# Earlier start of the first w_in product, later GpSimd side work, flat window sums and an earlier first query take in the pooling input stage

A Trainium2 kernel in raw Bass, reviewed for correctness before it was run.

## The reference

~~~python
import math
import jax
import jax.numpy as jnp
from jax import lax
import numpy as np
D_MODEL = 1024
BATCH = 1
SEQ = 1024
DEPTH = 2
DEC_BATCH = 8
DEC_SEQ = 8
PAST_LEN = 4096
PAGE_SIZE = 128
HEAD_DIM = 64
NSA_HEADS = 12
NSA_KV_HEADS = 2
NSA_GROUP = NSA_HEADS // NSA_KV_HEADS
NSA_WIDTH = NSA_HEADS * HEAD_DIM
NSA_KV_WIDTH = NSA_KV_HEADS * HEAD_DIM
CMP_BLOCK = 64
CMP_HIDDEN = 128
SLC_BLOCK = CMP_BLOCK
SLC_TOPN = 16
WINDOW = 512
Q_CHUNK = 64
FORCED_SCORE = 1e4
XATTN_HEADS = 4
XATTN_WIDTH = XATTN_HEADS * HEAD_DIM
N_MEM = 256
POOL_WINDOWS = (2, 4, 8, 16)
POOL_GROUPS = len(POOL_WINDOWS)
POOL_GROUP_DIM = 192
POOL_WIDTH = POOL_GROUPS * POOL_GROUP_DIM
POOL_STATE = max(POOL_WINDOWS) - 1
MIX_WIDTH = NSA_WIDTH + XATTN_WIDTH
NSA_IN_WIDTH = NSA_WIDTH + 6 * NSA_KV_WIDTH + 3 * NSA_HEADS + XATTN_WIDTH
POOL_IN_WIDTH = POOL_WIDTH + XATTN_WIDTH
D_FF = 2816
CONV_WIDTH = 3
REL_BUCKETS = 32
REL_MAX_DIST = 128
N_NSA_LAYERS = (DEPTH + 1) // 2
N_POOL_LAYERS = DEPTH // 2
EPS = 1e-6
NEG_INF = -1e30
kernel_name = 'nsa_pool_hybrid_decode_step'
def rmsnorm(x, g):
    xf = x.astype(jnp.float32)
    y = xf * lax.rsqrt(jnp.mean(xf * xf, axis=-1, keepdims=True) + EPS)
    return (y * g.astype(jnp.float32)).astype(x.dtype)
def rel_bucket(dist):
    n = jnp.maximum(dist, 0)
    max_exact = REL_BUCKETS // 2
    nf = jnp.maximum(n, 1).astype(jnp.float32)
    large = max_exact + (jnp.log(nf / max_exact) / math.log(REL_MAX_DIST / max_exact)
                         * (REL_BUCKETS - max_exact)).astype(jnp.int32)
    large = jnp.minimum(large, REL_BUCKETS - 1)
    return jnp.where(n < max_exact, n, large)
def masked_softmax(logits, mask):
    p = jax.nn.softmax(jnp.where(mask, logits, NEG_INF), axis=-1)
    return jnp.where(mask, p, 0.0)
def compress(rows, pos, w1, b1, w2, b2):
    b, lc, g, dh = rows.shape
    blk = rows.reshape(b, lc // CMP_BLOCK, CMP_BLOCK, g, dh) + pos[None, None, :, None, :]
    h = jax.nn.gelu(jnp.einsum('bclgd,ldh->bcgh', blk, w1) + b1)
    return jnp.einsum('bcgh,hd->bcgd', h, w2) + b2
def nsa_sources(full, k_gain, cmp_params):
    cpos, cw1, cb1, cw2, cb2 = cmp_params
    b, l, _, g, dh = full.shape
    nc = l // CMP_BLOCK
    rc = full[:, :nc * CMP_BLOCK]
    kc = rmsnorm(compress(rc[:, :, 0], cpos[0], cw1[0], cb1[0], cw2[0], cb2[0]), k_gain)
    vc = compress(rc[:, :, 1], cpos[1], cw1[1], cb1[1], cw2[1], cb2[1])
    c_end = jnp.arange(nc, dtype=jnp.int32) * CMP_BLOCK + (CMP_BLOCK - 1)
    nb = -(-l // SLC_BLOCK)
    sel = jnp.pad(full[:, :, 2:4], ((0, 0), (0, nb * SLC_BLOCK - l), (0, 0), (0, 0), (0, 0)))
    sel = sel.reshape(b, nb, SLC_BLOCK, 2, g, dh)
    return kc, vc, c_end, sel[:, :, :, 0], sel[:, :, :, 1]
def nsa_attend(q, q_pos, gates, kc, vc, c_end, ks_blk, vs_blk, kw, vw, kw_pos, rel_bias):
    b, nq, g, r, dh = q.shape
    scale = dh ** -0.5
    nb = ks_blk.shape[1]
    nc = kc.shape[1]
    d_c = q_pos[:, None] - c_end[None, :]
    bias_c = rel_bias[rel_bucket(d_c)].transpose(2, 0, 1).reshape(g, r, nq, nc)
    l_c = jnp.einsum('bqgrd,bcgd->bgrqc', q, kc).astype(jnp.float32) * scale + bias_c
    p_c = masked_softmax(l_c, d_c >= 0)
    o_c = jnp.einsum('bgrqc,bcgd->bqgrd', p_c.astype(vc.dtype), vc)
    blk = jnp.arange(nb, dtype=jnp.int32)[None, :]
    cur = (q_pos // SLC_BLOCK)[:, None]
    valid = blk * SLC_BLOCK <= q_pos[:, None]
    forced = (blk == 0) | (blk == cur) | (blk == cur - 1)
    imp = jnp.pad(p_c.sum(axis=2), ((0, 0), (0, 0), (0, 0), (0, nb - nc)))
    score = jnp.where(valid, jnp.where(forced, FORCED_SCORE, imp), -1.0)
    top_val, top_idx = lax.top_k(score, min(SLC_TOPN, nb))
    n_sel = top_idx.shape[-1]
    bi = jnp.arange(b)[:, None, None, None]
    gi = jnp.arange(g)[None, :, None, None]
    k_sel = ks_blk.transpose(0, 3, 1, 2, 4)[bi, gi, top_idx]
    v_sel = vs_blk.transpose(0, 3, 1, 2, 4)[bi, gi, top_idx]
    pos_sel = top_idx[..., None] * SLC_BLOCK + jnp.arange(SLC_BLOCK, dtype=jnp.int32)
    d_s = q_pos[None, None, :, None, None] - pos_sel
    m_s = ((d_s >= 0) & (top_val >= 0.0)[..., None]).reshape(b, g, 1, nq, n_sel * SLC_BLOCK)
    rb = rel_bias.reshape(REL_BUCKETS, g, r)
    bias_s = jnp.moveaxis(rb[rel_bucket(d_s), gi[..., None]], -1, 2).reshape(b, g, r, nq, n_sel * SLC_BLOCK)
    l_s = jnp.einsum('bqgrd,bgqkld->bgrqkl', q, k_sel).astype(jnp.float32)
    l_s = l_s.reshape(b, g, r, nq, n_sel * SLC_BLOCK) * scale + bias_s
    p_s = masked_softmax(l_s, m_s)
    o_s = jnp.einsum('bgrqn,bgqnd->bqgrd', p_s.astype(v_sel.dtype),
                     v_sel.reshape(b, g, nq, n_sel * SLC_BLOCK, dh))
    d_w = q_pos[:, None] - kw_pos[None, :]
    m_w = (d_w >= 0) & (d_w <= WINDOW) & (kw_pos >= 0)[None, :]
    bias_w = rel_bias[rel_bucket(d_w)].transpose(2, 0, 1).reshape(g, r, nq, kw_pos.shape[0])
    l_w = jnp.einsum('bqgrd,bwgd->bgrqw', q, kw).astype(jnp.float32) * scale + bias_w
    p_w = masked_softmax(l_w, m_w)
    o_w = jnp.einsum('bgrqw,bwgd->bqgrd', p_w.astype(vw.dtype), vw)
    o = gates[..., 0:1] * o_c + gates[..., 1:2] * o_s + gates[..., 2:3] * o_w
    return o.reshape(b, nq, g * r * dh)
def nsa_mix(z, q_gain, k_gain, cmp_params, rel_bias, past_rows, win_buf):
    b, l, _ = z.shape
    o1 = NSA_WIDTH + 6 * NSA_KV_WIDTH
    q = rmsnorm(z[..., :NSA_WIDTH].reshape(b, l, NSA_HEADS, HEAD_DIM), q_gain)
    q = q.reshape(b, l, NSA_KV_HEADS, NSA_GROUP, HEAD_DIM)
    kv = z[..., NSA_WIDTH:o1].reshape(b, l, 6, NSA_KV_HEADS, HEAD_DIM)
    gates = jax.nn.sigmoid(z[..., o1:o1 + 3 * NSA_HEADS]).reshape(b, l, NSA_KV_HEADS, NSA_GROUP, 3)
    k_slc = rmsnorm(kv[:, :, 2], k_gain)
    k_win = rmsnorm(kv[:, :, 4], k_gain)
    new_rows = jnp.stack([kv[:, :, 0], kv[:, :, 1], k_slc, kv[:, :, 3]], axis=2)
    win_rows = jnp.stack([k_win, kv[:, :, 5]], axis=2)
    if past_rows is None:
        pos0 = 0
        full = new_rows
    else:
        pos0 = past_rows.shape[1]
        full = jnp.concatenate([past_rows, new_rows], axis=1)
    kc, vc, c_end, ks_blk, vs_blk = nsa_sources(full, k_gain, cmp_params)
    if win_buf is None:
        win_pad = jnp.pad(win_rows, ((0, 0), (WINDOW, 0), (0, 0), (0, 0), (0, 0)))
        def chunk(i):
            s0 = i * Q_CHUNK
            qc = lax.dynamic_slice_in_dim(q, s0, Q_CHUNK, axis=1)
            gc = lax.dynamic_slice_in_dim(gates, s0, Q_CHUNK, axis=1)
            wc = lax.dynamic_slice_in_dim(win_pad, s0, WINDOW + Q_CHUNK, axis=1)
            q_pos = s0 + jnp.arange(Q_CHUNK, dtype=jnp.int32)
            kw_pos = s0 - WINDOW + jnp.arange(WINDOW + Q_CHUNK, dtype=jnp.int32)
            return nsa_attend(qc, q_pos, gc, kc, vc, c_end, ks_blk, vs_blk,
                              wc[:, :, 0], wc[:, :, 1], kw_pos, rel_bias)
        outs = lax.map(chunk, jnp.arange(l // Q_CHUNK, dtype=jnp.int32))
        out = outs.transpose(1, 0, 2, 3).reshape(b, l, NSA_WIDTH)
        new_win = win_rows[:, -min(WINDOW, l):]
    else:
        wb = win_buf.shape[1]
        wall = jnp.concatenate([win_buf, win_rows], axis=1)
        q_pos = pos0 + jnp.arange(l, dtype=jnp.int32)
        kw_pos = pos0 - wb + jnp.arange(wb + l, dtype=jnp.int32)
        out = nsa_attend(q, q_pos, gates, kc, vc, c_end, ks_blk, vs_blk,
                         wall[:, :, 0], wall[:, :, 1], kw_pos, rel_bias)
        new_win = wall[:, -wb:]
    return out, new_rows, new_win
def pool_mix(u, pos0, prev, w_grp, scale):
    b, l, _ = u.shape
    ext = jnp.concatenate([prev, u], axis=1).astype(jnp.float32)
    cs = jnp.cumsum(jnp.pad(ext, ((0, 0), (1, 0), (0, 0))), axis=1)
    pos = pos0 + jnp.arange(l, dtype=jnp.int32)
    e0 = POOL_STATE + 1
    outs = []
    for gidx, w in enumerate(POOL_WINDOWS):
        sl = slice(gidx * POOL_GROUP_DIM, (gidx + 1) * POOL_GROUP_DIM)
        s = cs[:, e0:e0 + l, sl] - cs[:, e0 - w:e0 - w + l, sl]
        cnt = jnp.minimum(w, pos + 1).astype(jnp.float32)[None, :, None]
        outs.append(s / cnt)
    pooled = (jnp.concatenate(outs, axis=-1) - u.astype(jnp.float32)).astype(u.dtype)
    mixed = jnp.einsum('blgc,gcd->blgd', pooled.reshape(b, l, POOL_GROUPS, POOL_GROUP_DIM), w_grp)
    return mixed.reshape(b, l, POOL_WIDTH) * scale, ext[:, -POOL_STATE:].astype(u.dtype)
def memory_kv(mem, g_mem, w_mem_kv, xk_gain):
    b, m, _ = mem.shape
    kv = (rmsnorm(mem, g_mem) @ w_mem_kv).reshape(b, m, 2, XATTN_HEADS, HEAD_DIM)
    return jnp.stack([rmsnorm(kv[:, :, 0], xk_gain), kv[:, :, 1]], axis=2)
def memory_attend(zq, xq_gain, mkv):
    b, l, _ = zq.shape
    q = rmsnorm(zq.reshape(b, l, XATTN_HEADS, HEAD_DIM), xq_gain)
    logits = jnp.einsum('blhd,bmhd->bhlm', q, mkv[:, :, 0]).astype(jnp.float32) * HEAD_DIM ** -0.5
    p = jax.nn.softmax(logits, axis=-1).astype(mkv.dtype)
    return jnp.einsum('bhlm,bmhd->blhd', p, mkv[:, :, 1]).reshape(b, l, XATTN_WIDTH)
def conv_ffn(h, prev, w_up, conv_w, conv_b, w_down):
    l = h.shape[1]
    u = h @ w_up
    ext = jnp.concatenate([prev, u], axis=1)
    y = conv_b + sum(conv_w[k] * ext[:, k:k + l] for k in range(CONV_WIDTH))
    a, v = jnp.split(y, 2, axis=-1)
    return (jax.nn.silu(a) * v) @ w_down, ext[:, -(CONV_WIDTH - 1):]
def setup_inputs(seed: int = 0) -> dict:
    key = jax.random.key(seed)
    keys = iter(jax.random.split(key, 48))
    def nrm(shape, scale):
        return jax.random.normal(next(keys), shape, jnp.float32) * scale
    n_pages = PAST_LEN // PAGE_SIZE
    n_used = DEC_BATCH * n_pages
    n_phys = n_used + (n_used + 3) // 4
    wb = min(WINDOW, PAST_LEN)
    page_table = jax.random.permutation(next(keys), n_phys)[:n_used].reshape(DEC_BATCH, n_pages).astype(jnp.int32)
    return {
        'x_prompt': nrm((BATCH, SEQ, D_MODEL), 1.0),
        'x_sample': nrm((DEC_BATCH, DEC_SEQ, D_MODEL), 1.0),
        'cache_nsa_kv': nrm((N_NSA_LAYERS, n_phys, PAGE_SIZE, 4, NSA_KV_HEADS, HEAD_DIM), 1.0),
        'cache_nsa_win': nrm((N_NSA_LAYERS, DEC_BATCH, wb, 2, NSA_KV_HEADS, HEAD_DIM), 1.0),
        'cache_mem_kv': nrm((DEPTH, DEC_BATCH, N_MEM, 2, XATTN_HEADS, HEAD_DIM), 1.0),
        'state_pool': nrm((N_POOL_LAYERS, DEC_BATCH, POOL_STATE, POOL_WIDTH), 1.0),
        'state_ffn_conv': nrm((DEPTH, DEC_BATCH, CONV_WIDTH - 1, 2 * D_FF), 1.0),
        'page_table': page_table,
        'mem_prompt': nrm((BATCH, N_MEM, D_MODEL), 1.0),
        'rel_bias': nrm((REL_BUCKETS, NSA_HEADS), 0.5),
        'g_mix': 1.0 + nrm((DEPTH, D_MODEL), 0.05),
        'g_mem': 1.0 + nrm((DEPTH, D_MODEL), 0.05),
        'g_ffn': 1.0 + nrm((DEPTH, D_MODEL), 0.05),
        'w_in_nsa': nrm((N_NSA_LAYERS, D_MODEL, NSA_IN_WIDTH), D_MODEL ** -0.5),
        'q_gain_nsa': 1.0 + nrm((N_NSA_LAYERS, HEAD_DIM), 0.05),
        'k_gain_nsa': 1.0 + nrm((N_NSA_LAYERS, HEAD_DIM), 0.05),
        'cmp_pos': nrm((N_NSA_LAYERS, 2, CMP_BLOCK, HEAD_DIM), 0.1),
        'cmp_w1': nrm((N_NSA_LAYERS, 2, CMP_BLOCK, HEAD_DIM, CMP_HIDDEN), (CMP_BLOCK * HEAD_DIM) ** -0.5),
        'cmp_b1': nrm((N_NSA_LAYERS, 2, CMP_HIDDEN), 0.01),
        'cmp_w2': nrm((N_NSA_LAYERS, 2, CMP_HIDDEN, HEAD_DIM), CMP_HIDDEN ** -0.5),
        'cmp_b2': nrm((N_NSA_LAYERS, 2, HEAD_DIM), 0.01),
        'w_in_pool': nrm((N_POOL_LAYERS, D_MODEL, POOL_IN_WIDTH), D_MODEL ** -0.5),
        'w_pool_grp': nrm((N_POOL_LAYERS, POOL_GROUPS, POOL_GROUP_DIM, POOL_GROUP_DIM), POOL_GROUP_DIM ** -0.5),
        'pool_scale': 1.0 + nrm((N_POOL_LAYERS, POOL_WIDTH), 0.05),
        'w_mem_kv': nrm((DEPTH, D_MODEL, 2 * XATTN_WIDTH), D_MODEL ** -0.5),
        'xq_gain': 1.0 + nrm((DEPTH, HEAD_DIM), 0.05),
        'xk_gain': 1.0 + nrm((DEPTH, HEAD_DIM), 0.05),
        'w_out': nrm((DEPTH, MIX_WIDTH, D_MODEL), MIX_WIDTH ** -0.5),
        'w_up': nrm((DEPTH, D_MODEL, 2 * D_FF), D_MODEL ** -0.5),
        'conv_w': nrm((DEPTH, CONV_WIDTH, 2 * D_FF), CONV_WIDTH ** -0.5),
        'conv_b': nrm((DEPTH, 2 * D_FF), 0.01),
        'w_down': nrm((DEPTH, D_FF, D_MODEL), D_FF ** -0.5),
    }
def reference(x_prompt, x_sample, cache_nsa_kv, cache_nsa_win, cache_mem_kv, state_pool, state_ffn_conv,
              page_table, mem_prompt, rel_bias, g_mix, g_mem, g_ffn, w_in_nsa, q_gain_nsa, k_gain_nsa,
              cmp_pos, cmp_w1, cmp_b1, cmp_w2, cmp_b2, w_in_pool, w_pool_grp, pool_scale, w_mem_kv,
              xq_gain, xk_gain, w_out, w_up, conv_w, conv_b, w_down):
    n_pages = page_table.shape[1]
    past_len = n_pages * PAGE_SIZE
    yp, ys = x_prompt, x_sample
    bp, bs = yp.shape[0], ys.shape[0]
    nsa_kv_p, nsa_kv_s, nsa_win_p, nsa_win_s = [], [], [], []
    mem_kv_p, pool_p, pool_s, conv_p, conv_s = [], [], [], [], []
    for i in range(DEPTH):
        j = i // 2
        xn_p = rmsnorm(yp, g_mix[i])
        xn_s = rmsnorm(ys, g_mix[i])
        mkv_p = memory_kv(mem_prompt, g_mem[i], w_mem_kv[i], xk_gain[i])
        mkv_s = cache_mem_kv[i]
        mem_kv_p.append(mkv_p)
        if i % 2 == 0:
            zp = xn_p @ w_in_nsa[j]
            zs = xn_s @ w_in_nsa[j]
            cmp_params = (cmp_pos[j], cmp_w1[j], cmp_b1[j], cmp_w2[j], cmp_b2[j])
            past_rows = cache_nsa_kv[j, page_table].reshape(bs, past_len, 4, NSA_KV_HEADS, HEAD_DIM)
            mix_p, rows_p, win_p = nsa_mix(zp, q_gain_nsa[j], k_gain_nsa[j], cmp_params, rel_bias, None, None)
            mix_s, rows_s, win_s = nsa_mix(zs, q_gain_nsa[j], k_gain_nsa[j], cmp_params, rel_bias,
                                           past_rows, cache_nsa_win[j])
            nsa_kv_p.append(rows_p)
            nsa_kv_s.append(rows_s)
            nsa_win_p.append(win_p)
            nsa_win_s.append(win_s)
        else:
            zp = xn_p @ w_in_pool[j]
            zs = xn_s @ w_in_pool[j]
            mix_p, st_p = pool_mix(zp[..., :POOL_WIDTH], 0, jnp.zeros((bp, POOL_STATE, POOL_WIDTH), zp.dtype),
                                   w_pool_grp[j], pool_scale[j])
            mix_s, st_s = pool_mix(zs[..., :POOL_WIDTH], past_len, state_pool[j], w_pool_grp[j], pool_scale[j])
            pool_p.append(st_p)
            pool_s.append(st_s)
        att_p = memory_attend(zp[..., -XATTN_WIDTH:], xq_gain[i], mkv_p)
        att_s = memory_attend(zs[..., -XATTN_WIDTH:], xq_gain[i], mkv_s)
        yp = yp + jnp.concatenate([mix_p, att_p], axis=-1) @ w_out[i]
        ys = ys + jnp.concatenate([mix_s, att_s], axis=-1) @ w_out[i]
        f_p, c_p = conv_ffn(rmsnorm(yp, g_ffn[i]), jnp.zeros((bp, CONV_WIDTH - 1, 2 * D_FF), yp.dtype),
                            w_up[i], conv_w[i], conv_b[i], w_down[i])
        f_s, c_s = conv_ffn(rmsnorm(ys, g_ffn[i]), state_ffn_conv[i], w_up[i], conv_w[i], conv_b[i], w_down[i])
        yp = yp + f_p
        ys = ys + f_s
        conv_p.append(c_p)
        conv_s.append(c_s)
    return (yp, ys, jnp.stack(nsa_kv_p), jnp.stack(nsa_kv_s), jnp.stack(nsa_win_p), jnp.stack(nsa_win_s),
            jnp.stack(mem_kv_p), jnp.stack(pool_p), jnp.stack(pool_s), jnp.stack(conv_p), jnp.stack(conv_s))
_drawn_inputs = setup_inputs
def setup_inputs(seed=0):
    import zlib
    import numpy as np
    out = dict(_drawn_inputs(seed))
    spreads = {}
    factors = {'q_gain_nsa': 8.0, 'cmp_b1': 8.0, 'cmp_b2': 8.0, 'xq_gain': 8.0, 'conv_b': 5.962}
    for name, (base, spread) in spreads.items():
        noise = np.random.default_rng([zlib.crc32(name.encode()), seed]).standard_normal(out[name].shape)
        drawn = base * np.exp(spread * noise) if base else spread * noise
        out[name] = jnp.asarray(drawn.astype(out[name].dtype))
    for name, factor in factors.items():
        out[name] = (out[name] * factor).astype(out[name].dtype)
    return out
~~~

## The kernel before

This version passed the check below.

Parts that the change does not touch are left out, as marked.

~~~python
from contextlib import ExitStack
import math
import numpy as np
import concourse.bass as bass
from concourse import mybir
F32 = mybir.dt.float32
F32R = mybir.dt.float32r
I32 = mybir.dt.int32
ALU = mybir.AluOpType
ACT = mybir.ActivationFunctionType
X = mybir.AxisListType.X
P = 128
D_MODEL = 1024
KC = D_MODEL // P
SEQ = 1024
B, L = 8, 8
TS = B * L
TE = SEQ + TS
T = TE + 4
QT = SEQ // P
PAST = 4096
PAGE = 128
PAGES = PAST // PAGE
HD = 64
G, R = 2, 6
H = G * R
ROWS = H * L
GR = R * L
CB = 64
L2 = CB // 2
NCP = SEQ // CB
NCS = PAST // CB
NBS = NCS + 1
WINDOW = 512
XH = 4
NMEM = 256
DFF = 2816
FC = DFF // P
PARTS = (6, 6, 5, 5)
PG = 192
NPC = 6
POOLW = (2, 4, 8, 16)
PST = 15
BUCKETS = 32
RW = 384
NEG = -1e30
FORCED = 1e4
SCALE = HD ** -0.5
LOWEST = -3e38
TAIL = P + L
NT = ((0, 512), (512, 512), (1024, T - 1024))
CUTS = 3
CUT = T // CUTS
Z_Q, Z_KS, Z_KW, Z_XQ, Z_KC, Z_VC, Z_VS, Z_VW, Z_GATE = 0, 6, 7, 8, 10, 11, 12, 13, 14
NZ = 15
NORMED = 10
WHOLE = NORMED + 2
# ... lines 58 to 79 left out
class Kernel:
# ... lines 81 to 85 left out
    def sb(self, ctx, name, shape, dtype=F32):
        self.made += 1
        t = ctx.enter_context(self.nc.sbuf_tensor(f"{name}_{self.made}", shape, dtype))
        self.at[t.name] = self.nc.sbuf_base - 4 * math.prod(shape[1:])
        return t
    def retire(self, sems):
        for s in self.cleared:
            self.nc.release_semaphore(s)
# ... lines 94 to 96 left out
    def sem(self, ctx, name):
# ... lines 98 to 101 left out
        self.sems.append(self.nc.alloc_semaphore(f"{name}_{self.made}"))
# ... lines 103 to 106 left out
LOOKUP = 32
# ... lines 108 to 144 left out
def bias_views(k, area):
    flat = area[:, :, :, :].rearrange("p a b n -> p (a b n)")
    used = [0]
    def take(shape):
        n = math.prod(shape)
        used[0] += n
# ... lines 151 to 297 left out
def project(k, name, w, w_src, n, terms, make_tokens, read, following=(), late_load=None):
    cols = len(terms) * P
    with ExitStack() as ctx:
# ... lines 301 to 305 left out
        def _(sp):
            def late():
                if late_load:
                    tokens.wait_ready(sp)
                    sp.dma_start(late_load[0][:], late_load[1].rearrange("k p t -> p k t")).then_inc(late_loaded, 16)
            if w.fetched:
# ... lines 312 to 317 left out
        def _(pool):
            w.start_pool(pool)
            rest_of_pairs(pool, n, lambda m, j, s: w.part(k, pool, m, j, s, cols), w.parted)
            w.part_next(k, pool, n, following)
        @block.tensor
        def _(pe):
            w.start_pe(pe)
            def multiply(m, j, s):
                ready = (lambda i: tokens.wait_chunk(pe, i)) if isinstance(m, int) and m == 0 else None
                pe.wait_ge(taken, m + 1)
                w.multiply(pe, m, s, terms, cut_set(k, s), ready)
            pairs(pe, n, multiply, lambda: None)
        @block.scalar
        def _(act):
            tokens.act(act)
        @block.vector
        def _(dve):
            dve.sem_inc(taken, 2)
            tokens.dve(dve)
            if late_load:
                dve.wait_ge(late_loaded, 16)
            def take(m, j, s):
                w.wait_product(dve, m)
                read(dve, m, s).then_inc(taken, 1)
            pairs(dve, n, take)
    w.finish_stage(n, following)
def first_stage(k, ctx, w, x, x_loaded, parts, z, gain):
    nc, c = k.nc, k.cst
    HALF = KC // 2
# ... lines 347 to 349 left out
    top = NZ * T // 8 * 8 - 2 * wide
    def cut(t, at, shape):
        n = math.prod(shape)
        flat = t[:, :, :].rearrange("p a n -> p (a n)")[:, at:at + n]
        return flat.rearrange("p (a b) -> p a b", a=shape[0])
    def over(t, at, name, shape, kind):
        return nc.alloc_sbuf_tensor_at(name, [P, *shape], kind, offset=k.at[t.name] + 4 * at)
    w_high = [cut(parts[0], 0, (KC, 4 * P)), over(z, top, "mem_weights_high1", (KC, 4 * P), F32R)]
    w_low = [cut(parts[0], wide, (KC, 4 * P)), over(z, top + wide, "mem_weights_low1", (KC, 4 * P), F32R)]
    mem_high = [cut(parts[1], 0, (KC, NMEM)), over(z, top - tokens_n, "memory_high1", (KC, NMEM), F32R)]
    mem_low = [cut(parts[1], tokens_n, (KC, NMEM)), over(z, top - 2 * tokens_n, "memory_low1", (KC, NMEM), F32R)]
    mem_w = over(parts[1], 2 * tokens_n, "mem_weights", (KC, 4 * P), F32)
    mem = cut(z, top - 3 * tokens_n, (KC, NMEM))
    sq_b = cut(z, 0, (HALF, NMEM))
# ... lines 364 to 374 left out
    row_ready = k.sem(ctx, "bias_row_product")
    row_copied = k.sem(ctx, "bias_row_copied")
    mem_loaded = [k.sem(ctx, f"memory_loaded{h}") for h in range(2)]
    early_loaded = k.sem(ctx, "early_constants_loaded")
# ... lines 379 to 394 left out
    taken = k.sem(ctx, "w_in0_taken")
    tokens = Scaled(k, ctx, x, parts, gain, (z[:, NZ - 2:NZ, :], x[:, 0, :]), x_loaded)
    terms = [(P, parts[0][:, kk, :], parts[1][:, kk, :]) for kk in range(KC)]
    block = ctx.enter_context(nc.Block())
    total = k.ps[:, 4, NMEM:2 * NMEM]
    total_by_token = k.ps[:, 5, NMEM:NMEM + 2]
    row_bank = k.ps[0:H, 3, 0:RW]
    def half(h):
        return slice(h * HALF, (h + 1) * HALF)
    def keys_bank(layer, ch):
        return k.ps[:, 4 * layer + ch, 0:NMEM]
# ... lines 406 to 410 left out
    def _(sp):
# ... lines 412 to 416 left out
        for h in range(2):
            sp.dma_start(mem_w[:, half(h), :], k.ins["w_mem"][0][:, half(h), :]).then_inc(w_loaded[h], 16)
        late = [name for name in COMMON if name not in EARLY]
        for i in range(KC // 2 - 1):
            sp.dma_start(x[:, 2 * i:2 * i + 2, :], k.ins["x"][2 * i:2 * i + 2].rearrange("k p t -> p k t")).then_inc(x_loaded[i], 16)
        for name in late:
            sp.dma_start(c[name][:], k.ins[name]).then_inc(late_loaded, 16)
        for name in TABLES:
# ... lines 425 to 433 left out
        for layer in range(2):
            sp.wait_ge(written, layer + 1)
            sp.dma_start(k.outs["mem_k"][layer], k.mem_k[:, layer, :, :]).then_inc(stored, 16)
            sp.dma_start(k.outs["mem_v"][layer], k.mem_v[:, layer, :, :]).then_inc(stored, 16)
        sp.wait_ge(late_loaded, 16 * len(late))
        sp.wait_ge(k.row_stored, 16)
        sp.wait_ge(stored, 64)
    @block.gpsimd
    def _(pool):
# ... lines 443 to 447 left out
        pairs(pool, NZ, lambda m, j, s: w.part(k, pool, m, j, s, cols))
        tokens.wait_summed(pool)
        pool.memset(z[:, 0:NZ, TE:T], 0.0)
    @block.tensor
    def _(pe):
# ... lines 453 to 463 left out
        def products(layer, i):
            if i % HALF == 0:
                pe.wait_ge(w_split[i // HALF], layer + 1)
            pe.wait_ge(mem_split, layer * KC + i + 1)
            wh, wl, mh, ml = (t[layer][:, i, :] for t in (w_high, w_low, mem_high, mem_low))
            for ch in range(2):
                at = slice(ch * P, (ch + 1) * P)
                for n, (a, b) in enumerate(((wh, mh), (wh, ml), (wl, mh))):
                    pe.matmul(keys_bank(layer, ch), a[:, at], b, start=i == 0 and n == 0, stop=i == KC - 1 and n == 2)
            for mt in range(2):
                at = slice(mt * P, (mt + 1) * P)
                for n, (a, b) in enumerate(((mh, wh), (mh, wl), (ml, wh))):
                    last = pe.matmul(values_bank(layer, mt), a[:, at], b[:, 2 * P:4 * P], start=i == 0 and n == 0, stop=i == KC - 1 and n == 2)
            if i == KC - 1:
                last.then_inc(multiplied, 1)
        def key_sums(layer):
            pe.wait_ge(keys_squared, layer + 1)
            pe.matmul(keys_total(layer), c["halves"][:, :], raw_sq[layer], start=True, stop=True).then_inc(keys_summed, 1)
        for i in range(KC):
            products(0, i)
        pe.wait_ge(rooted, 1)
        for i in range(KC):
            if i == KC - 2:
                key_sums(0)
                pe.wait_ge(tables_loaded, 16 * len(TABLES))
                pe.matmul(row_bank, c["relx"], c["onehot"], start=True, stop=True).then_inc(row_ready, 1)
            products(1, i)
        pe.wait_ge(keys_rooted, 1)
        pe.wait_ge(row_copied, 1)
        def multiply(m, j, s):
            ready = (lambda i: tokens.wait_chunk(pe, i)) if isinstance(m, int) and m == 0 else None
            pe.wait_ge(taken, m + 1)
            w.multiply(pe, m, s, terms, cut_set(k, s), ready)
            if isinstance(m, int) and m == 0:
                key_sums(1)
        def sums():
            pe.wait_ge(taken, 3)
            pe.wait_ge(keys_rooted, 2)
            tokens.pe(pe)
        pairs(pe, NZ, multiply, sums)
    @block.scalar
    def _(act):
        act.wait_ge(early_loaded, 16 * len(EARLY))
        def squares(h):
            act.wait_ge(mem_loaded[h], 16)
            act.activation(sq[h][:, :, :], mem[:, half(h), :], ACT.Square).then_inc(squared, 1)
        def round_memory(layer, h):
            for i in range(h * HALF, (h + 1) * HALF):
                act.activation(mem_high[layer][:, i, :], mem[:, i, :], ACT.Copy, scale=c["g_mem"][:, layer, i:i + 1]).then_inc(mem_rounded, 1)
        def round_weights(layer, h):
            act.wait_ge(w_loaded[2 * layer + h], 16)
            act.activation(w_high[layer][:, half(h), :], mem_w[:, half(h), :], ACT.Copy).then_inc(w_rounded, 1)
        def square_keys(layer):
            act.wait_ge(scaled, layer + 1)
            act.activation(raw_sq[layer], k.mem_k[:, layer, :, :], ACT.Square).then_inc(keys_squared, 1)
        def root_keys(layer):
            act.wait_ge(keys_summed, layer + 1)
            act.activation(key_rms[layer].rearrange("p a n -> p (a n)"), keys_total(layer), ACT.Sqrt, bias=c["norm_bias"][:, Z_KS:Z_KS + 1],
                           scale=c["norm_scale"][:, Z_KS:Z_KS + 1]).then_inc(keys_rooted, 1)
        squares(0)
        round_memory(0, 0)
        squares(1)
        round_memory(0, 1)
# ... lines 527 to 538 left out
        def between(i):
            if i == KC - 2:
                root_keys(0)
                act.wait_ge(row_copied, 1)
                act.dma_start(bass.AP(k.row_dram.tensor, 0, [[RW, H], [H * RW, P], [1, RW]]),
                              row[:, :].rearrange("h (o n) -> h o n", o=1).broadcast_to([H, P, RW])).then_inc(k.row_stored, 16)
            if i == KC - 1:
                square_keys(1)
            if i == KC + 1:
                root_keys(1)
        tokens.act(act, between)
    @block.vector
    def _(dve):
# ... lines 552 to 588 left out
        def between(i):
            if i == KC - 3:
                dve.wait_ge(row_ready, 1)
                dve.tensor_copy(row[:, :], row_bank).then_inc(row_copied, 1)
            if i == KC - 1:
                scale(1)
                finish(0)
        tokens.dve(dve, between)
        def take(m, j, s):
            w.wait_product(dve, m)
            for zm, r, banks in with_banks(k, s, z[:, m, :], tokens.rms):
                if isinstance(m, int) and m < 2:
                    last = dve.tensor_copy(zm, banks)
# ... lines 602 to 604 left out
        def scale_first():
            finish(1)
            tokens.invert(dve)
            for m in range(2):
                dve.tensor_tensor(z[:, m, 0:TE], z[:, m, 0:TE], tokens.rms[:, 0:TE], ALU.mult)
        pairs(dve, NZ, take, scale_first)
    w.finish_stage(NZ, ())
def front(k, z, zs, spare, comp_k, comp_v, w1, gates):
    nc, c = k.nc, k.cst
    HN = 2 * NORMED
    CHUNKS = [(t * P, min(P, T - t * P)) for t in range(-(-T // P))]
    NCH = len(CHUNKS)
    OWN = NCP // 2
    QP = PAGES * 2 * G
    QO = OWN * 2 * G
    WIDE = QP + QO
    FROM = Z_KS * 2, (Z_KW + 1) * 2
    names = COMPRESSION + ["head_spread"]
    QB = 4
    units = [(m, a, cols) for m in range(NORMED) for a, cols in NT]
    SPREAD_IN = 15
# ... lines 626 to 908 left out
def prompt_attention(k, z, gates, area, comp_k, comp_v, mix):
    nc, c = k.nc, k.cst
    WK = WINDOW + P
    CUTW = 3 * P
    NEAR = 2 * P
    SMALL = 4 * P
    RING = 3
    PERIODS = [(i, x) for i in range(R) for x in range(QT // 2)]
    NP = len(PERIODS)
    PHASES = 6
    units = [(i, t) for i, x in PERIODS for t in (x, QT - 1 - x)]
    UN = len(units)
    with ExitStack() as ctx:
# ... lines 922 to 955 left out
        def window(u):
# ... lines 957 to 959 left out
            return win_large[:, s, :, :] if s < RING - 1 else third_win
        def widths(u):
            w = (units[u][1] + 1) * P
            return w, w if u % 2 == 0 else WK
# ... lines 964 to 974 left out
        NGR = len(groups)
        NB = -(-NGR // 2)
# ... lines 977 to 1077 left out
        def _(dve):
# ... lines 1079 to 1083 left out
            def far(h, n):
                return k.near_bias[:, h, 0:1].broadcast_to([P, n])
            def take(dst, src, bias, u, which, x):
                return dve.tensor_tensor_reduce(dst, src, bias, 1.0, LOWEST, ALU.add, ALU.max, mx[:, slot(u), which, x:x + 1])
            def causal(u, at, dst, g, branch):
# ... lines 1089 to 1095 left out
            def blocks(u, at, g, col):
                i, t = units[u]
                return take(lc[:, slot(u), g, :], bank(at, g)[:, col:col + NCP], k.block_bias[:, i + g * R, 16 - 2 * t:32 - 2 * t], u, g * 3 + 2, 0)
            def lower(u):
                s = slot(u)
                dve.drain()
# ... lines 1102 to 1189 left out
        def _(act):
# ... lines 1191 to 1208 left out
            STEPS = 5
# ... lines 1210 to 1217 left out
            def place(u):
                i, t = units[u]
                act.wait_ge(valued, u + 1)
                act.activation(mix[:, i, t * P:(t + 1) * P], out(u), ACT.Copy).then_inc(placed, 1)
            for u in range(3):
                step = exponentials(u)
# ... lines 1224 to 1241 left out
BUFFERS = 3
# ... lines 1243 to 1258 left out
def sample_attention(k, zs, comp_k, comp_v, mix, past, spare, past_spare, first):
    nc, c = k.nc, k.cst
    WIN = WINDOW + L
    KEYS = PAST + L
    GL = G * L
    PARTS_OF_MAX = 9
    CHUNK = 512
    NS = 1 + PAST // CHUNK
# ... lines 1267 to 1269 left out
    NG = len(turn_groups)
    PIECES = ((0, 10 * P), (10 * P, 20 * P), (20 * P, KEYS))
    PIECE_OF = [None] + [next(x for x, (a, e) in enumerate(PIECES) if g[-1][1] < e) for g in turn_groups[1:]]
    with ExitStack() as ctx:
        past.kv.append(k.sb(ctx, "past_rows2", [P, PAGES, 2 * P])[:, :, :])
        spare = spare.rearrange("p a n -> p (a n)")
        used = [0]
        def in_spare(rows, *shape):
            at, used[0] = used[0], used[0] + math.prod(shape)
            names = "abc"[:len(shape)]
# ... lines 1280 to 1467 left out
        def _(act):
# ... lines 1469 to 1478 left out
            def exp_window(b):
                act.wait_ge(win_maxed, b + 1)
                act.activation(lw[0:ROWS, b % 2, 0:WIN], lw[0:ROWS, b % 2, 0:WIN], ACT.Exp, bias=nm[:, b, 0:1], accum_out=sums[:, b, 0:1]).then_inc(win_exped, 1)
            def exp_keys(b, x):
                if x == 0:
                    act.wait_ge(key_maxed, b + 1)
                a, e = PIECES[x]
                act.activation(ls[b % 2][:, a:e], ls[b % 2][:, a:e], ACT.Exp, bias=nm[:, b, 1:2], accum_out=parts[:, b, x:x + 1]).then_inc(key_exped, 1)
            exp_window(0)
            for b in range(B):
# ... lines 1489 to 1506 left out
        def _(dve):
# ... lines 1508 to 1560 left out
            def maximum(b, which, src, done):
# ... lines 1562 to 1564 left out
                dve.tensor_scalar(nm[:, b, which:which + 1], mx[:, b, which:which + 1], -1.0, None, ALU.mult).then_inc(done, 1)
            def take(b, u):
                at = b * NS + u
                bank = k.ps[0:ROWS, at % 3, :]
# ... lines 1569 to 1628 left out
def memory_attention(k, layer, xq, mix_out, past=None, ahead=0, reload=None):
    nc, c = k.nc, k.cst
    NB4 = 4
    STEPS = QT + B // NB4
    with ExitStack() as ctx:
# ... lines 1634 to 1673 left out
        VALUES, BACK = 6, 7
# ... lines 1675 to 1753 left out
        def _(dve):
# ... lines 1755 to 1764 left out
            def copy_first(n):
# ... lines 1766 to 1768 left out
                dve.wait_ge(exped, n + 1)
                dve.reciprocal(rs[:, n % 4, 0:heads], sums[:, n % 2, 0:heads])
                dve.wait_ge(turned, turns_before(n, 0) + 1)
                if n >= 2:
# ... lines 1773 to 1788 left out
            for h in range(XH):
                rows = slice((h % 2) * HD, (h % 2 + 1) * HD)
                dve.tensor_copy(qd[rows, h // 2, :, h, :], samples(xq[rows, h // 2, :]))
            dve.drain().then_inc(placed, 1)
# ... lines 1793 to 1799 left out
        def _(act):
            def place(n):
# ... lines 1802 to 1804 left out
                else:
                    for h in range(XH):
                        rows = slice((h % 2) * HD, (h % 2 + 1) * HD)
                        src = k.ps[rows, BACK, (h // 2) * P:(h // 2 + 1) * P].rearrange("p (b h q) -> p b h q", b=NB4, h=XH)[:, :, h, :]
                        b0 = (n - QT) * NB4
                        last = act.activation(samples(mix_out[rows, h // 2, :])[:, b0:b0 + NB4, :], src, ACT.Copy)
                last.then_inc(stored, 1)
            def exponentials(n):
# ... lines 1813 to 1819 left out
                for h in range(heads):
                    last = act.activation(pr[:, n % 2, h * NMEM:(h + 1) * NMEM], score_view(n)[:, h * NMEM:(h + 1) * NMEM],
                                          ACT.Exp, bias=mx[:, n % 2, h:h + 1], accum_out=sums[:, n % 2, h:h + 1])
                last.then_inc(exped, 1)
            def copy_second(n):
# ... lines 1825 to 1839 left out
def pooled_input(k, w, w_src, x, x_saved, mix, xn, following):
    nc, c = k.nc, k.cst
    EP, ES = PST + SEQ, PST + L
    W = EP + B * ES
# ... lines 1844 to 1846 left out
    NTILES = len(tiles)
    HR = 4
    cols = KC * P
    head = (CUTS - 1) * CUT
    with ExitStack() as ctx:
# ... lines 1852 to 1861 left out
        def in_spare(n):
            at[0] += n
            return spare[:, at[0] - n:at[0]]
        ext = [in_spare(W) for _ in range(2)]
        sa, sb_ = in_spare(W), in_spare(W)
        held = [in_spare(T) for _ in range(2)]
        state = in_spare(NPC * B * PST).rearrange("p (c n) -> p c n", c=NPC)
        rstd = mix[0:HR, 5, :]
        under = mix[:, 0:3, :].rearrange("p a n -> p (a n)")
        raw = under[:, 0:NPC * 3 * P].rearrange("p (m y n) -> p m y n", m=NPC, y=3)
        tails = under[:, NPC * 3 * P:NPC * 3 * P + NPC * PST * (1 + B)].rearrange("p (c n) -> p c n", c=NPC)
        pooled = [held[n % 2] for n in range(NPC - 1)] + [mix[:, 3, :]]
        tokens = Scaled(k, ctx, x, xn, c["g_mix"][:, 1, :], (mix[:, NPC:NPC + 2, :], mix[:, 5, :]))
        rms = tokens.rms
        terms = [(P, xn[0][:, kk, :], xn[1][:, kk, :]) for kk in range(KC)]
        def parts_of(n):
# ... lines 1878 to 1899 left out
        def windows(ch):
            return (POOLW[ch],) if ch < groups else POOLW[2 * (ch - groups):2 * (ch - groups) + 2]
        def parts(buf):
            return buf[:, 0:EP], buf[:, EP:W].rearrange("p (b n) -> p b n", b=B)
        def piece(x_):
            return slice(x_ * CUT, (x_ + 1) * CUT)
        @block.sync
        def _(sp):
            for name in POOLING:
                sp.dma_start(c[name][:], k.ins[name]).then_inc(loaded, 16)
            sp.dma_start(raw, k.ins["w_grp"]).then_inc(loaded, 16)
            sp.dma_start(pick[:], k.ins["head_pick"][:, 0:2, 0:HR]).then_inc(loaded, 16)
            sp.dma_start(spread_w[:], k.ins["head_spread"][0:HR, 0:2, :]).then_inc(loaded, 16)
            for t in range(w.fetched, NTILES):
                w.load(sp, t, t % 2, w_src[tiles[t]], cols)
                if t == w.fetched:
                    sp.wait_ge(x_saved, 16 * KC)
                    tokens.wait_read(sp)
                    sp.dma_start(state, k.ins["pool_state"]).then_inc(state_loaded, 16)
            w.load_next(sp, NTILES, following)
            sp.wait_ge(tailed, NPC)
            sp.dma_start(k.outs["pool"], tails).then_inc(stored, 16)
            sp.wait_ge(stored, 16)
        @block.gpsimd
        def _(pool):
            w.start_pool(pool)
            pool.memset(mix[:, 3, TE:T], 0.0)
            tokens.wait_summed(pool)
            pool.memset(mix[:, NPC:NPC + 2, TE:T], 0.0)
            for t in range(w.parted, NTILES):
                w.part(k, pool, t, t // 2, t % 2, cols)
                if t == w.parted:
                    pool.wait_ge(x_saved, 16 * KC)
                    tokens.wait_read(pool)
                    for n in range(2):
                        pool.memset(ext[n][:, 0:PST], 0.0)
                        pool.memset(held[n][:, TE:T], 0.0)
                    pool.drain().then_inc(zeroed, 1)
                if t == w.parted + 1:
                    pool.wait_ge(loaded, 16 * (len(POOLING) + 3))
                    pool.tensor_scalar(wh[:], raw, 1.0, None, ALU.mult)
                    pool.drain()
                    pool.tensor_tensor(wl[:], raw, wh[:].bitcast(F32), ALU.subtract).then_inc(weights_split, 1)
            w.part_next(k, pool, NTILES, following)
        @block.tensor
        def _(pe):
            w.start_pe(pe)
            def tile(t):
                if t >= 2:
                    pe.wait_ge(taken, t - 1)
                w.multiply(pe, t, t % 2, terms, cut_set(k, t % 2), (lambda i: tokens.wait_chunk(pe, i)) if t == 0 else None)
            def group(n):
                m = order[n]
                x_ = m // 2 if m < groups else m - groups
                of = [2 * x_, 2 * x_ + 1, groups + x_] if m >= groups else [m, groups + x_]
                if n < 2:
                    pe.wait_ge(taken, NTILES - 1 + n)
                else:
                    pe.wait_ge(scaled, n - 1)
                pe.wait_ge(split, 3 if n < 3 else NPC)
                banks = cut_set(k, n % 2)
                for y, ch in enumerate(of):
                    ph, pl = parts_of(order.index(ch))
                    for z_, (a, b) in enumerate(((wh, ph), (wh, pl), (wl, ph))):
                        for cut in range(CUTS):
                            last = pe.matmul(banks[:, cut, :], a[:, m, y, :], b[:, piece(cut)],
                                             start=y == 0 and z_ == 0, stop=y == len(of) - 1 and z_ == 2)
                last.then_inc(multiplied, 1)
            def head_sum(x_):
                for m, sq in enumerate((sa, sb_)):
                    pe.wait_ge(squared, m + 1)
                    last = pe.matmul(k.ps[0:HR, 6 + x_ % 2, 0:CUT], pick[:, m, :], sq[:, piece(x_)], start=m == 0, stop=m == 1)
# ... lines 1972 to 1980 left out
            pe.wait_ge(taken, 1)
            tokens.pe(pe)
            for t in range(2, NTILES):
                tile(t)
            pe.wait_ge(weights_split, 1)
# ... lines 1986 to 2001 left out
            group(5)
        @block.vector
        def _(dve):
            tokens.dve(dve)
            def pieces(n):
                ep, es = parts(ext[n % 2])
                bs = cut_set(k, n % 2)
                return ((ep[:, PST:PST + head].rearrange("p (b n) -> p b n", n=CUT), bs[:, 0:CUTS - 1, :],
                         rms[:, 0:head].rearrange("p (b n) -> p b n", n=CUT)),
                        (ep[:, PST + head:EP], bs[:, CUTS - 1, 0:SEQ - head], rms[:, head:SEQ]),
                        (es[:, :, PST:ES], bs[:, CUTS - 1, SEQ - head:TE - head].rearrange("p (b n) -> p b n", b=B), samples(rms)))
            def take(n):
                w.wait_product(dve, n)
                dve.wait_ge(tailed, n - 1)
                for dst, src, r in pieces(n):
                    last = dve.tensor_tensor(dst, src, r, ALU.mult)
                last.then_inc(taken, 1)
                dve.drain().then_inc(placed, 1)
            def lower(n):
                ph, pl = parts_of(n)
                dve.wait_ge(rounded, n + 1)
                dve.tensor_tensor(pl, pooled[n], ph.bitcast(F32), ALU.subtract).then_inc(split, 1)
            def sums(n):
                ch = order[n]
                widths = windows(ch)
                ep, es = parts(ext[n % 2])
                dve.wait_ge(state_placed, n + 1)
                cp, cs, span, nxt = ep, es, 1, sa
                while span < widths[-1]:
                    np_, ns = parts(nxt)
                    lo = 2 * span - 1
                    for to, of, end in ((np_, cp, EP), (ns, cs, ES)):
                        a = (slice(None),) * (len(of.shape) - 1)
                        late, early = a + (slice(lo, end),), a + (slice(lo - span, end - span),)
                        if span < widths[0]:
                            dve.tensor_tensor(to[late], of[late], of[early], ALU.add)
                        else:
                            dve.scalar_tensor_tensor(out=to[late], in0=of[early], scalar=c["pool_upper"][:, 0:1], in1=of[late],
                                                     op0=ALU.mult, op1=ALU.add)
                    dve.drain()
                    cp, cs, span, nxt = np_, ns, 2 * span, sb_ if nxt is sa else sa
                dve.tensor_tensor(cp[:, PST:PST + 16], cp[:, PST:PST + 16], c["pool_counts"][:, ch, :], ALU.mult)
                dve.drain()
                share = c["pool_share"][:, ch:ch + 1]
                dve.scalar_tensor_tensor(out=pooled[n][:, 0:SEQ], in0=cp[:, PST:EP], scalar=share, in1=ep[:, PST:EP],
                                         op0=ALU.mult, op1=ALU.subtract)
                dve.scalar_tensor_tensor(out=samples(pooled[n]), in0=cs[:, :, PST:ES], scalar=share, in1=es[:, :, PST:ES],
                                         op0=ALU.mult, op1=ALU.subtract)
                dve.drain().then_inc(done, 1)
            dve.wait_ge(zeroed, 1)
            for n in range(2):
                w.wait_product(dve, n)
                for dst, src, _ in pieces(n):
                    last = dve.tensor_copy(dst, src)
                last.then_inc(taken, 1)
            tokens.invert(dve)
            for n in range(2):
                for dst, _, r in pieces(n):
                    dve.tensor_tensor(dst, dst, r, ALU.mult)
                dve.drain().then_inc(placed, 1)
            dve.wait_ge(loaded, 16 * (len(POOLING) + 3))
            for n in range(NPC):
                if n >= 2:
                    take(n)
                sums(n)
                if 1 <= n <= 3:
                    lower(n - 1)
            for m in range(2):
                w.wait_product(dve, NPC + m)
                for q, r, banks in with_banks(k, m, mix[:, NPC + m, :], rms):
                    last = dve.tensor_tensor(q, banks, r, ALU.mult)
                last.then_inc(taken, 1)
            for n in range(3, NPC):
                lower(n)
            for x_ in range(CUTS):
                dve.wait_ge(rooted, x_ + 1)
                dve.reciprocal(rstd[:, piece(x_)], rstd[:, piece(x_)]).then_inc(inverted, 1)
            for u in range(2 * CUTS):
                m, x_ = u % 2, u // 2
                q = mix[:, NPC + m, piece(x_)]
                dve.wait_ge(spread, u + 1)
                dve.scalar_tensor_tensor(out=q, in0=q, scalar=c["gains"][:, NORMED + m:NORMED + m + 1],
                                         in1=k.ps[:, 6 + (u + 1) % 2, 0:CUT], op0=ALU.mult, op1=ALU.mult).then_inc(normed, 1)
        @block.scalar
        def _(act):
            tokens.act(act)
            act.wait_ge(state_loaded, 16)
            act.wait_ge(zeroed, 1)
            def round_high(n):
                act.wait_ge(done, n + 1)
                act.activation(parts_of(n)[0], pooled[n], ACT.Copy).then_inc(rounded, 1)
            def out(n):
                m = order[n]
                act.wait_ge(multiplied, n + 1)
                act.activation(in_cuts(mix[:, m, :]), cut_set(k, n % 2), ACT.Copy, scale=c["pool_scale"][:, m:m + 1]).then_inc(scaled, 1)
            def square(m, sq):
                act.wait_ge(taken, NPC + m + 1)
                act.activation(sq[:, 0:T], mix[:, NPC + m, :], ACT.Square).then_inc(squared, 1)
            def head_root(x_):
                act.wait_ge(summed, x_ + 1)
                act.activation(rstd[:, piece(x_)], k.ps[0:HR, 6 + x_ % 2, 0:CUT], ACT.Sqrt, bias=c["norm_bias"][0:HR, Z_Q:Z_Q + 1],
                               scale=c["norm_scale"][0:HR, Z_Q:Z_Q + 1]).then_inc(rooted, 1)
            for n, ch in enumerate(order):
                ep, es = parts(ext[n % 2])
                if n >= 2:
                    act.wait_ge(done, n - 1)
                act.activation(es[:, :, 0:PST], state[:, ch, :].rearrange("p (b n) -> p b n", b=B), ACT.Copy).then_inc(state_placed, 1)
                act.wait_ge(placed, n + 1)
                act.wait_ge(state_placed, n + 1)
                act.activation(tails[:, ch, 0:PST], ep[:, SEQ:EP], ACT.Copy)
                act.activation(tails[:, ch, PST:].rearrange("p (b n) -> p b n", b=B), es[:, :, L:ES], ACT.Copy).then_inc(tailed, 1)
                if 1 <= n <= 3:
                    round_high(n - 1)
            act.wait_ge(loaded, 16 * (len(POOLING) + 3))
            act.wait_ge(done, NPC)
            square(0, sa)
            w.wait_product(act, NTILES - 1)
            for n in range(3, NPC):
                round_high(n)
            square(1, sb_)
            out(0)
            out(1)
# ... lines 2124 to 2128 left out
            for n in range(3, NPC):
                out(n)
    w.finish_stage(NTILES, following)
def conv_ffn(k, layer, w, xn, x, following=(), result=None, saved=None):
    nc, c = k.nc, k.cst
    EP, ES = SEQ + 2, L + 2
    W = EP + B * ES
# ... lines 2136 to 2141 left out
    with ExitStack() as ctx:
# ... lines 2143 to 2147 left out
        tails = k.sb(ctx, "conv_tails", [P, 2 * FC, 2 * (1 + B)])
        ext = k.sb(ctx, "conv_ext", [P, 2, W])
        y = k.sb(ctx, "conv_out", [P, 2, T])
        taken = k.sem(ctx, "banks_taken")
# ... lines 2152 to 2164 left out
        ALL = down_base(len(PARTS) - 1) + KC
# ... lines 2166 to 2179 left out
        def _(sp):
# ... lines 2181 to 2193 left out
            sp.dma_start(k.outs["conv"][layer], tails[:]).then_inc(stored, 16)
            if result is not None:
                for m in range(KC):
                    sp.wait_ge(taken, ALL - KC + m + 3)
# ... lines 2198 to 2202 left out
        def _(pool):
            w.start_pool(pool)
            def up_step(p, m, base):
                for av in range(w.parted if isinstance(m, int) and m == p == 0 else 0, 2):
                    w.part(k, pool, m * 2 + (base + av), m + base // 2, av, KC * P)
            def down_step(p, m, n):
# ... lines 2209 to 2213 left out
        def _(pe):
# ... lines 2215 to 2221 left out
            def down_step(p, m, n):
                pe.wait_ge(finished, starts[p] + n + 1)
                for s in range(2):
                    t = m * 2 + (down_base(p) + s)
                    pe.wait_ge(taken, t + 1)
                    w.multiply(pe, t, s, [(P, gh[:, i, :], gl[:, i, :]) for i in range(n)], cut_set(k, s))
            def sums():
                pe.wait_ge(taken, 3)
                norm.pe(pe)
            def last_down(p, n):
                for only in (range(0, n - 1), range(n - 1, n)):
                    pe.wait_ge(finished, starts[p] + only[-1] + 2)
                    for s in range(2):
                        t = down_base(p) + s
                        pe.wait_ge(taken, t + 1)
                        w.multiply(pe, t, s, [(P, gh[:, i, :], gl[:, i, :]) for i in range(n)], cut_set(k, s), only=only)
            stream(pe, up_step, down_step, sums, last_down)
        def ext_parts(av):
            return ext[:, av, 0:EP], ext[:, av, EP:W].rearrange("p (b n) -> p b n", b=B)
        @block.scalar
        def _(act):
# ... lines 2243 to 2341 left out
CONSTANTS = dict(
# ... lines 2343 to 2352 left out
SMALL_INTEGERS = ("page_table",)
TABLES = ["onehot", "relx"]
COMPRESSION = ["cmp_pos", "cmp_b1", "cmp_w2", "cmp_b2k", "cmp_b2v"]
ATTENTION = ["edge_mask", "block_mask", "win_mask", "diag", "branch"]
SAMPLES = ["sum_heads", "spread_heads"]
HEADS = ["head_pick", "head_spread", "head_scale", "head_bias"]
POOLING = ["pool_scale", "pool_counts", "pool_share", "pool_upper"]
CONVOLUTION = ["conv_b", "conv_w", "conv_state"]
EARLY = ["g_mem", "ones", "norm_bias", "norm_scale", "halves", "xk_gain"]
COMMON = [n for n in CONSTANTS if n not in HEADS + TABLES + COMPRESSION + ATTENTION + SAMPLES + POOLING + CONVOLUTION]
def decoder(nc, ins, outs, n_pages):
    with ExitStack() as ctx:
        k = Kernel(nc, ctx, ins, outs)
        k.n_pages = n_pages
        k.ps = ctx.enter_context(nc.psum_tensor("banks", [P, 8, 512], F32))
        k.cst = {}
        k.passed = ctx.enter_context(nc.semaphore("passed"))
        x_loaded = [ctx.enter_context(nc.semaphore(f"x_loaded{i}")) for i in range(KC // 2)]
        k.x_saved = ctx.enter_context(nc.semaphore("tokens_saved"))
        k.x_dram = nc.dram_tensor("tokens_scratch", [P, KC, T], F32, kind="Internal").ap()
        k.row_dram = nc.dram_tensor("bias_row_scratch", [P, H, RW], F32, kind="Internal").ap()
        k.row_stored = ctx.enter_context(nc.semaphore("bias_row_stored"))
# ... lines 2375 to 2379 left out
        def two_parts(octx, name, n):
            return tuple(k.sb(octx, name + x, [P, n, T], F32R) for x in ("_high", "_low"))
        def whole_terms(parts, n):
            return [(P, parts[0][:, kk, :], parts[1][:, kk, :]) for kk in range(n)]
        def add(dve, m, s):
# ... lines 2385 to 2564 left out
_OUTS = dict(y=[P, KC, T], rows=[P, Z_GATE - Z_KS, T], win_k=[B, P, WINDOW], win_v=[B, WINDOW, P],
             mem_k=[2, P, 2, NMEM], mem_v=[2, P, 2, 2 * P], pool=[P, NPC, PST * (1 + B)],
             conv=[2, P, 2 * FC, 2 * (1 + B)])
def kernel(**inputs):
# ... lines 2569 to 2573 left out
    ins = {n: nc.dram_tensor(f"in_{n}", v.shape, mybir.dt.from_np(v.dtype), kind="ExternalInput").ap() for n, v in arrays.items()}
    outs = {n: nc.dram_tensor(f"out_{n}", s, F32, kind="ExternalOutput").ap() for n, s in _OUTS.items()}
# ... lines 2576 to 2597 left out
~~~

## The change

The change removes waits that hold engines back at the start of two projection stages. In `first_stage`, the PE begins the first w_in product before the bias row has been copied out, and waits for that copy only before the second product. In `pooled_input`, GpSimd splits the first weight tiles before it clears pads and splits the group weights. DVE computes each window doubling as one instruction over prompt and samples together, and takes the first query tile before the last window sum so that the PE can start the group products sooner.

~~~diff
--- before.py
+++ after.py
@@ -488,15 +488,15 @@
                 pe.wait_ge(tables_loaded, 16 * len(TABLES))
                 pe.matmul(row_bank, c["relx"], c["onehot"], start=True, stop=True).then_inc(row_ready, 1)
             products(1, i)
         pe.wait_ge(keys_rooted, 1)
-        pe.wait_ge(row_copied, 1)
         def multiply(m, j, s):
             ready = (lambda i: tokens.wait_chunk(pe, i)) if isinstance(m, int) and m == 0 else None
             pe.wait_ge(taken, m + 1)
             w.multiply(pe, m, s, terms, cut_set(k, s), ready)
             if isinstance(m, int) and m == 0:
                 key_sums(1)
+                pe.wait_ge(row_copied, 1)
         def sums():
             pe.wait_ge(taken, 3)
             pe.wait_ge(keys_rooted, 2)
             tokens.pe(pe)
@@ -1923,20 +1923,19 @@
         @block.gpsimd
         def _(pool):
             w.start_pool(pool)
             pool.memset(mix[:, 3, TE:T], 0.0)
-            tokens.wait_summed(pool)
-            pool.memset(mix[:, NPC:NPC + 2, TE:T], 0.0)
             for t in range(w.parted, NTILES):
                 w.part(k, pool, t, t // 2, t % 2, cols)
-                if t == w.parted:
+                if t == 2:
                     pool.wait_ge(x_saved, 16 * KC)
                     tokens.wait_read(pool)
                     for n in range(2):
                         pool.memset(ext[n][:, 0:PST], 0.0)
                         pool.memset(held[n][:, TE:T], 0.0)
                     pool.drain().then_inc(zeroed, 1)
-                if t == w.parted + 1:
+                    pool.memset(mix[:, NPC:NPC + 2, TE:T], 0.0)
+                if t == NTILES - 2:
                     pool.wait_ge(loaded, 16 * (len(POOLING) + 3))
                     pool.tensor_scalar(wh[:], raw, 1.0, None, ALU.mult)
                     pool.drain()
                     pool.tensor_tensor(wl[:], raw, wh[:].bitcast(F32), ALU.subtract).then_inc(weights_split, 1)
@@ -2025,22 +2024,19 @@
                 ch = order[n]
                 widths = windows(ch)
                 ep, es = parts(ext[n % 2])
                 dve.wait_ge(state_placed, n + 1)
-                cp, cs, span, nxt = ep, es, 1, sa
+                of, span, to = ext[n % 2], 1, sa
                 while span < widths[-1]:
-                    np_, ns = parts(nxt)
-                    lo = 2 * span - 1
-                    for to, of, end in ((np_, cp, EP), (ns, cs, ES)):
-                        a = (slice(None),) * (len(of.shape) - 1)
-                        late, early = a + (slice(lo, end),), a + (slice(lo - span, end - span),)
-                        if span < widths[0]:
-                            dve.tensor_tensor(to[late], of[late], of[early], ALU.add)
-                        else:
-                            dve.scalar_tensor_tensor(out=to[late], in0=of[early], scalar=c["pool_upper"][:, 0:1], in1=of[late],
-                                                     op0=ALU.mult, op1=ALU.add)
+                    late, early = slice(2 * span - 1, W), slice(span - 1, W - span)
+                    if span < widths[0]:
+                        dve.tensor_tensor(to[:, late], of[:, late], of[:, early], ALU.add)
+                    else:
+                        dve.scalar_tensor_tensor(out=to[:, late], in0=of[:, early], scalar=c["pool_upper"][:, 0:1], in1=of[:, late],
+                                                 op0=ALU.mult, op1=ALU.add)
                     dve.drain()
-                    cp, cs, span, nxt = np_, ns, 2 * span, sb_ if nxt is sa else sa
+                    of, span, to = to, 2 * span, sb_ if to is sa else sa
+                cp, cs = parts(of)
                 dve.tensor_tensor(cp[:, PST:PST + 16], cp[:, PST:PST + 16], c["pool_counts"][:, ch, :], ALU.mult)
                 dve.drain()
                 share = c["pool_share"][:, ch:ch + 1]
                 dve.scalar_tensor_tensor(out=pooled[n][:, 0:SEQ], in0=cp[:, PST:EP], scalar=share, in1=ep[:, PST:EP],
@@ -2059,19 +2055,22 @@
                 for dst, _, r in pieces(n):
                     dve.tensor_tensor(dst, dst, r, ALU.mult)
                 dve.drain().then_inc(placed, 1)
             dve.wait_ge(loaded, 16 * (len(POOLING) + 3))
-            for n in range(NPC):
-                if n >= 2:
-                    take(n)
-                sums(n)
-                if 1 <= n <= 3:
-                    lower(n - 1)
-            for m in range(2):
+            def query(m):
                 w.wait_product(dve, NPC + m)
                 for q, r, banks in with_banks(k, m, mix[:, NPC + m, :], rms):
                     last = dve.tensor_tensor(q, banks, r, ALU.mult)
                 last.then_inc(taken, 1)
+            for n in range(NPC):
+                if n >= 2:
+                    take(n)
+                if n == NPC - 1:
+                    query(0)
+                sums(n)
+                if 1 <= n <= 3:
+                    lower(n - 1)
+            query(1)
             for n in range(3, NPC):
                 lower(n)
             for x_ in range(CUTS):
                 dve.wait_ge(rooted, x_ + 1)
~~~

## The check

The check is the build for the chip, then a run in the instruction-level simulator with its race detector on. The run must end, and the outputs must be finite and agree with the reference within bounds. The ways it can end:

A. it passes
B. a data race: two accesses to the same memory (SBUF, PSUM or DRAM) that nothing orders, a PSUM bank conflict among them
C. a semaphore race: a wait that different increments can meet, or an increment or clear that is not ordered with a wait and can change what the wait sees
D. deadlock or hang: instructions wait on each other for ever, whether the build finds the cycle, the simulator stops, or the run times out
E. NaN or inf turns up in an output or on the way
F. wrong values: finite, but they differ from the reference by more than the check allows
G. a read of memory that was never written or still holds another tile's data, or an access out of bounds
H. the build refuses the kernel: no space, an operand or instruction that the hardware rules do not allow, or a check of the builder such as low-precision accumulation
I. the chip stops the program with an error

## The review, before the run

**Bias row (`first_stage`).** `row_bank` is bank 3. The use of `6 + x_ % 2` beside both `cut_set`s implies that set 0 is banks 0–2 and set 1 is banks 3–5. Product 0 therefore does not touch bank 3, and the moved `pe.wait_ge(row_copied, 1)` still precedes product 1. It also follows `key_sums(1)`, whose squares ACT issues after its own `row_copied` wait, so it adds no cycle. Layer 0's key sum is still guarded by `keys_rooted`. Its scaled keys had to be ready before `key_sums(0)`.

**Flat window sums.** `late` and `early` both have W−2·span+1 elements. Each level writes from 2·span−1, and the next level reads from exactly that column, so no unwritten prefix is read. The first columns of a sample now mix in the preceding sequence. Only offsets ≥ PST = 15 are used, and a 16-wide window there reaches back to offset 0 of the same sample. All W = 1039 + 8·23 = 1223 columns of `ext` are written: pool zeros, `take`, and ACT's state under `state_placed`. The masked form multiplies finite data by 0 or 1. The `sa`/`sb_` alternation is evaluated with the old `to` and is correct, and the drains are kept.

**Counts of `taken`.** Takes 0–5 give 6, `query(0)` gives 7 and `query(1)` gives 8, in the same order as before. `group(0)` waits for 7, `group(1)` for 8, and `square(m)` for 7+m. `square(0, sa)` still follows `done` ≥ 6, so `sums(5)` has finished with `sa`. `group(0)` may now overlap `sums(5)`, which visibly writes only `sa`, `sb_` and `mix[:, 3, :]`. `query(0)` needs product 6, hence `taken` ≥ 5 and `part(6)`, both reachable.

**GpSimd order.** `w.parted` is at most 2, judging by the two-slot loops, so `t == 2` occurs. `part(2)` needs tile 0's product, and tiles 0 and 1 need no `taken`, so delaying `zeroed` creates no cycle. `weights_split` now follows `part(6)`. `part(7)` comes after it and the PE waits for it only after tile 7. `raw` stays intact until `out(n)`, which follows `multiplied` and therefore `weights_split`.

**Least trusted: `pool.memset(mix[:, NPC:NPC + 2, TE:T], 0.0)`.** These planes are passed to `Scaled` as scratch. `tokens.wait_summed(pool)` guarded the memset before; now only `tokens.wait_read(pool)` does, and the memset follows the `zeroed` increment.

Two things could go wrong:

- If `wait_read` covers only the reads of x, DVE's last addition of squares could still be reading a plane, unordered.
- If `tokens.pe` reads one of these planes, nothing orders that read with the memset, since PE is released by `zeroed` through `taken`.

The old code limits the possibilities. `wait_summed` stood before `zeroed`, and `tokens.pe` needs `taken`, which needs `zeroed`. So `wait_summed` cannot mean the PE's sum, or the old version would have hung. It must mark the end of the accumulation of squares, after which the planes counted as free. This suggests that the PE reads the third plane, `mix[:, 5, :]`. All reads of x include ACT's squares, and `wait_read` plausibly waits on the accumulation that consumes them. The class is not shown, so this is the open risk.

The later reader is closed. ACT's `square(m)` reads the pad after `taken` ≥ 7, which follows product 6 and so `part(6)`, issued behind the memset on the same queue. `query` is taken to write only up to TE, as the separate pad memset implies.

**Other.** There is no new allocation and no dtype change. Operands start at partition 0, and the instructions are of kinds already used. Numerics at the columns used are the same additions as before.

Chances: A 0.60, B 0.27, C 0.02, D 0.04, E 0.01, F 0.03, G 0.02, H 0.01, I 0.00.

Forecast: A

## The result

The version failed with a data race.

~~~text
RaceCondition: Single-core race (core 0)
WRITE(mixed_266) without proper synchronization with prior op READ(mixed_266) which is DVE instruction #2756, but this WRITE is only synchronized with DVE instructions through #2755.
Prior Instruction I-18699 : DVE TensorTensor out=[dt.float32@mixed_266_set+5460:[[8736, 128], [1, 1092]]] in=[dt.float32@mixed_266_set+5460:[[8736, 128], [1, 1092]], dt.float32@mixed_266_set+6552:[[8736, 128], [1, 1092]]] op=AluOpType.add  update:S[squares_added_282]++1
Current Instruction I-17848 :  PL Memset out=[dt.float32@mixed_266_set+7640:[[8736, 128], [1092, 2], [1, 4]]] mode=Const constant=0 
~~~

## The repair

A later version passed the same check. Against the failing version:

~~~diff
--- before.py
+++ after.py
@@ -1927,18 +1927,19 @@
             for t in range(w.parted, NTILES):
                 w.part(k, pool, t, t // 2, t % 2, cols)
                 if t == 2:
                     pool.wait_ge(x_saved, 16 * KC)
                     tokens.wait_read(pool)
                     for n in range(2):
                         pool.memset(ext[n][:, 0:PST], 0.0)
                         pool.memset(held[n][:, TE:T], 0.0)
                     pool.drain().then_inc(zeroed, 1)
+                    tokens.wait_summed(pool)
                     pool.memset(mix[:, NPC:NPC + 2, TE:T], 0.0)
                 if t == NTILES - 2:
                     pool.wait_ge(loaded, 16 * (len(POOLING) + 3))
                     pool.tensor_scalar(wh[:], raw, 1.0, None, ALU.mult)
                     pool.drain()
                     pool.tensor_tensor(wl[:], raw, wh[:].bitcast(F32), ALU.subtract).then_inc(weights_split, 1)
             w.part_next(k, pool, NTILES, following)
         @block.tensor
         def _(pe):
~~~

## Why

The fault is in `pooled_input`, on the GpSimd queue. The change removed these two lines from the top of the block:

`tokens.wait_summed(pool)`
`pool.memset(mix[:, NPC:NPC + 2, TE:T], 0.0)`

It put only the memset back, at the end of the `if t == 2:` branch. What now precedes it there is `pool.wait_ge(x_saved, 16 * KC)`, `tokens.wait_read(pool)`, the other memsets and the drain.

The offsets in the message identify both parties. T is 1024 + 64 + 4 = 1092, and mix has 8736 / 1092 = 8 planes. The memset starts at 7640 = 6·1092 + 1088, with two rows of four elements. That is planes 6 and 7, columns TE to T, which is exactly `mix[:, NPC:NPC + 2, TE:T]` with NPC = 6.

The earlier read is a DVE add whose output and first input are at 5460 = 5·1092, and whose second input is at 6552 = 6·1092. It covers 1092 columns. It therefore adds plane 6 into plane 5 over the full width, pad included, and then increments `squares_added_282`.

These are the planes handed over in `tokens = Scaled(k, ctx, x, xn, c["g_mix"][:, 1, :], (mix[:, NPC:NPC + 2, :], mix[:, 5, :]))`. The class `Scaled` is not printed; by the message and the name of the add's semaphore, planes 6 and 7 hold squares, and plane 5 holds their running sum. The add then belongs to the accumulation of squares in `tokens.dve(dve)`.

The overlap is plane 6, columns 1088 to 1091. The waits left in front of the memset order it after DVE instruction #2755. The add is #2756, one later. The read of a square plane can still be in flight when GpSimd writes zeros there, and no semaphore says otherwise. The `zeroed` drain does not help, because it orders GpSimd's own work only.

The repair adds one line, `tokens.wait_summed(pool)`, between the `zeroed` increment and the memset. That restores the order the earlier version had. It is a cure and not a silencing: the write now waits for an event that, by the run that passed, comes after the reported addition.

It adds no cycle. DVE runs `tokens.dve(dve)` before `dve.wait_ge(zeroed, 1)`, and the earlier version already passed with `wait_summed` in front of `zeroed`. Placing it after `zeroed` leaves the pads of `ext` and `held` free to be cleared without it.

The repair touches nothing else. The moved `row_copied` wait, the flat window sums, the early `query(0)` and the later weight split stand unchanged in the version that passed. They have nothing to do with the failure.

Some things stay open. The bodies of `wait_read` and `wait_summed` are not printed, so what #2755 does is not shown, nor by which semaphore the memset is ordered after it. Which trip of the accumulation the add belongs to is not settled. The tool reports one pair only, so it does not say whether an add over plane 7 was exposed as well.

## On a chip

On a chip the two accesses would be just as unordered: the Trainium skill's architecture overview says the engines run independently and that unsynchronised access to the same memory is a real hazard. The overlap is four pad columns of one plane of squares. The add in the message works column by column, so harm to real tokens is not shown, and the bodies that use the sum are not printed.

## The review in hindsight

The review named the cause and then chose another letter. It singled out this memset, and it wrote that if `wait_read` covers only the reads of x, "DVE's last addition of squares could still be reading a plane, unordered." The tool reported a pair of that kind; whether the add was the last one is not settled. It gave B 0.27 and forecast A.

The step that went wrong is: "All reads of x include ACT's squares, and `wait_read` plausibly waits on the accumulation that consumes them." Nothing printed supports the second half. The addition that reads a square comes after the read of x that made the square. A wait for the reads of x alone can be met while the add is still running.

The printed code leaned the other way. The old `pooled_input` used both waits: `wait_summed` stood directly before the memset of the square planes, and `wait_read` directly before the memsets of `ext` and `held`. `first_stage` has the same pairing: `tokens.wait_summed(pool)` stands directly before `pool.memset(z[:, 0:NZ, TE:T], 0.0)`, whose last two planes are its `Scaled` scratch. The review itself had worked out that `wait_summed` must mark the end of the accumulation after which the planes are free. Removing that wait, with only one of a different name left, should have made B the forecast.

The items it called safe were not contradicted by the passing repair.

## What to carry to other kernels

When a write is moved and the wait in front of it is dropped, ask which reader that wait was waiting for, and find a wait for the same reader at the new place. A wait that the source has been read does not by itself cover the next engine's read of what was computed from it: here nothing ordered an addition of squares before the clearing of the scratch planes. Clearing a few pad columns can conflict with a reader that takes the full width, so compare column ranges on both sides. Where two stages put the same wait before the same kind of write, treat the pairing as a requirement until the wait's body shows otherwise.
